# A change to a kernel

A Trainium2 kernel in raw Bass. Each change is traced through the code before it is run; then its result is given, and at the end why.

## The inputs

From the reference program:

~~~python
D_MODEL = 1024
BATCH = 1
SEQ = 512
DEPTH = 1
CHUNK = 64
Q_BLOCK = 128
PLE_DIM = 256
EPS = 1e-6
NEG_INF = -1e30
MLA_HEADS = 8
MLA_Q_RANK = 256
MLA_KV_RANK = 128
MLA_NOPE = 64
MLA_ROPE = 32
MLA_QK = MLA_NOPE + MLA_ROPE
MLA_V = 64
ROPE_THETA = 10000.0
DIFF_HEADS = 4
DIFF_QK = 64
DIFF_V = 2 * DIFF_QK
MIX_WIDTH = MLA_HEADS * MLA_V + DIFF_HEADS * DIFF_V
NUM_BUCKETS = 32
MAX_DISTANCE = 1024
D_FF = 2816
CONV_WIDTH = 3
OFF_Q_LAT = 0
OFF_KV_LAT = OFF_Q_LAT + MLA_Q_RANK
OFF_K_ROPE = OFF_KV_LAT + MLA_KV_RANK
OFF_DIFF_Q = OFF_K_ROPE + MLA_ROPE
OFF_DIFF_K = OFF_DIFF_Q + DIFF_HEADS * 2 * DIFF_QK
OFF_DIFF_V = OFF_DIFF_K + DIFF_HEADS * 2 * DIFF_QK
IN_COLS = OFF_DIFF_V + DIFF_HEADS * DIFF_V
ATT_HEADS = 8
ATT_HEAD_DIM = 128
KV_LATENT = 256
IDX_HEADS = 8
IDX_DIM = 64
TOPK_MAX = 256
ATT_SCALE = ATT_HEAD_DIM ** -0.5
INDEX_SCALE = (IDX_HEADS ** -0.5) * (IDX_DIM ** -0.5)
DN_HEADS = 8
DN_DK = 128
DN_DV = 128
CONV_WIDTH_2 = 4
N_GROUPS = 4
EXPERT_TOPK = 2
def setup_inputs(seed=0):
    out = dict(first_inputs(seed))
    for name, value in second_inputs(seed + 1).items():
        if name != "x":
            out[name + "_2"] = value
    return out
def setup_inputs(seed=0):
    import zlib
    import numpy as np
    out = dict(_drawn_inputs(seed))
    spreads = {}
    factors = {'q_lat_norm_g': 4.518,
     'kv_lat_norm_g': 3.022,
     'mla_q_norm_g': 3.865,
     'mla_k_norm_g': 3.995,
     'lambda_q2': 7.09,
     'conv_b': 4.727,
     'ple_norm_g': 2.765,
     'b_ada_2': 3.912,
     'kv_norm_g_2': 22.82,
     'dn_norm_g_2': 22.091}
    for name, (base, spread) in spreads.items():
        noise = np.random.default_rng([zlib.crc32(name.encode()), seed]).standard_normal(out[name].shape)
        drawn = base * np.exp(spread * noise) if base else spread * noise
        out[name] = jnp.asarray(drawn.astype(out[name].dtype))
    for name, factor in factors.items():
        out[name] = (out[name] * factor).astype(out[name].dtype)
    return out
~~~

## The kernel

This version passes the check below. Parts that the changes do not touch are left out, as marked.

~~~python
import math
from collections import Counter
from contextlib import ExitStack
import numpy as np
import concourse.bass as bass
from concourse import mybir
ALU = mybir.AluOpType
ACT = mybir.ActivationFunctionType
AX = mybir.AxisListType
F32 = mybir.dt.float32
I32 = mybir.dt.int32
P = 128
SEQ, D = 512, 1024
# ... lines 14 to 18 left out
DIFF_H, DIFF_QK, DIFF_V = 4, 64, 128
# ... lines 20 to 43 left out
BIG = -3e38
# ... lines 45 to 59 left out
CONSTS, N_CONST = layout([
# ... lines 61 to 63 left out
    ("cos", NT * 16), ("sin", NT * 16), ("chunk_mask", 512), ("causal_mask", 512),
# ... lines 65 to 73 left out
def shape_constants():
# ... lines 75 to 86 left out
    put("chunk_mask", diag)
# ... lines 88 to 112 left out
def build(nc, t, out):
    SC1 = [nc.dram_tensor("relative_bias_lines", (P, DIFF_H, 640), F32, kind="Internal").ap(),
# ... lines 115 to 117 left out
    with ExitStack() as ctx:
        def sem(name):
            return ctx.enter_context(nc.semaphore(name))
# ... lines 121 to 145 left out
        def const(name, *dims):
            a, n = CONSTS[name]
            v = cst[:, a:a + n]
            return v.rearrange("p (a b) -> p a b", a=dims[0]) if dims else v
# ... lines 150 to 155 left out
        ident = const("ident")
# ... lines 157 to 163 left out
        stat8 = tiny(16)
        neg_max = tiny(8)
# ... lines 166 to 168 left out
        eps_col, ln_eps_col = tiny(1), tiny(1)
# ... lines 170 to 200 left out
        diff_bias = S1["kT"].rearrange("p a b -> p (a b)")[:, 0:4 * 512].rearrange("p (a b) -> p a b", a=4)
        diff_o = S1["v"]
        diff_s = [S1["s"][:, j, :] for j in range(4)] + [S1["lat"].rearrange("p a b -> p (a b)")[:, j * SEQ:(j + 1) * SEQ]
# ... lines 204 to 217 left out
        S4 = areas([("yT", (8, SEQ)), ("dnT", (8, SEQ)), ("q", (HG, SEQ)), ("k", (HG, SEQ)), ("v", (HG, SEQ)),
                    ("z", (NT, HG * DH))]
                   + [(n, (HG, P)) for n in ("tmp", "decay", "A", "AT", "qk", "qkT", "k_tail", "k_bg", "v_b",
                                             "X", "XT", "L0", "L1", "u", "wT", "state")]
# ... lines 222 to 240 left out
        yb = place(CONSTS["chunk_mask"][0], 2, D)
# ... lines 242 to 266 left out
        wide = flat_T[:, 928:928 + NT * 32].rearrange("p (a b) -> p a b", a=NT)
        picked = flat_T[:, 1152:1152 + 2 * NT * 32].rearrange("p (j a b) -> p j a b", j=2, a=NT)
        over_by = flat_T[:, 1408:1408 + EXPERTS * NT].rearrange("p (a b) -> p a b", a=EXPERTS)
        selected = flat_T[:, 1536:1536 + NT * 32].rearrange("p (a b) -> p a b", a=NT)
        slot_past = flat_T[:, 1088:1088 + BLOCKS]
        slot_hot = xg.rearrange("p (a b) -> p a b", a=2 * NT)
        pairs_of = place(M0 + 3 * D, EXPERTS, EXPERTS)
        assert BLOCKS == EXPERTS
        ints = ctx.enter_context(nc.sbuf_tensor("ints", [P, 3 * BLOCKS + SPARE + 1], I32))
        slot_token = ints[:, 0:BLOCKS]
        order_i = ints[:, BLOCKS:2 * BLOCKS + SPARE]
        slot_to = ints[:, 2 * BLOCKS + SPARE:3 * BLOCKS + SPARE]
        spare_i = ints[:, 3 * BLOCKS + SPARE:3 * BLOCKS + SPARE + 1]
        banks = [ctx.enter_context(nc.psum_tensor(f"bank{i}", [P, 512], F32)) for i in range(8)]
        dve_full, dve_free = sem("dve_ring_full"), sem("dve_ring_free")
        act_full, act_free = sem("act_ring_full"), sem("act_ring_free")
        loaded = sem("inputs_loaded")
        x_loaded = sem("x_loaded")
        p_loaded = sem("p_loaded")
        ln_loaded = sem("ln_rows_loaded")
        ln2_loaded = sem("ln_rows_2_loaded")
        route_loaded = sem("route_weights_loaded")
        w_full = [sem(f"weights_in_slot{i}") for i in range(SLOTS)]
        w_free = sem("weights_used_early")
# ... lines 291 to 297 stand in the diff
        to_pe = sem("dve_to_pe")
        to_pool, from_pool = sem("dve_to_pool"), sem("pool_to_pe")
        line_out, bias_in = sem("bias_line_written"), sem("bias_loaded")
        x_spilled = sem("x_rows_written")
        expand_loaded = sem("expansion_weights_loaded")
        items = []
        def w3(ap):
            return ap.rearrange("(k p) n -> p k n", p=P)
        def item(name, *loads):
            items.append((name, loads))
        def slot_view(n, k, width, extra=0):
            return place(ring + (n % SLOTS) * SLOT + extra, k, width)
        def add(name, src, k, width):
            n = len(items)
            item(name, (slot_view(n, k, width), w3(src)))
        W = {k: v[0] if len(v.shape) > 2 or k.startswith("w_") else v for k, v in t.items()}
        for name, a, b in (("lat", 0, LAT), ("dq", LAT, LAT + 512), ("dk", LAT + 512, LAT + 1024),
                           ("dv", LAT + 1024, LAT + 1536)):
            add(name, W["w_in"][:, a:b], KD, b - a)
        for c in range(12):
            add("ada", W["w_ada_2"][:, c * 512:(c + 1) * 512], KD, 512)
        for c in range(2):
            add("out", W["w_out"][:, c * 512:(c + 1) * 512], KD, 512)
# ... lines 321 to 363 left out
        mark = {}
        units = [(h, q) for h in range(8) for q in range(NT)]
        diff_units = [(h, q) for h in range(DIFF_H) for q in range(NT)]
# ... lines 367 to 399 left out
        xt_full, xt_taken, x_scaled = sem("x_turned"), sem("x_turned_taken"), sem("x_scaled")
        x_gathered = sem("x_gathered")
        x_back, x_grown = sem("x_rows_read_back"), sem("x_rows_times_alpha")
        mod_written, mod_back = sem("modulation_written"), sem("modulation_by_row")
        place_full = [sem(f"expert_weights_in_place{i}") for i in range(PLACES)]
        gate_full, up_full, silu_done, hb_ready = (sem(n) for n in ("gate_full", "up_full", "silu_done", "hidden"))
        ht_full, ht_taken, y_full = sem("hidden_turned"), sem("hidden_turned_taken"), sem("y_full")
        y0_taken, y1_taken = sem("y_left_taken"), sem("y_right_taken")
        y_stored = [sem(f"y_stored{i}") for i in range(2)]
        y_back = [sem(f"y_gathered{q}") for q in range(NT)]
        x_done, out_stored = sem("x_done"), sem("out_stored")
        tables_ready, experts_known = sem("tables_ready"), sem("experts_known")
        slots_known = sem("slots_known")
# ... lines 413 to 441 left out
        def _(pe):
            done = Counter()
            nxt = Counter()
            def bank(ring_name):
                n = done[ring_name]
# ... lines 447 to 450 left out
            def full(last, ring_name):
                done[ring_name] += 1
                last.then_inc(dve_full if ring_name == "dve" else act_full, 1)
            def taken(ring_name):
                pe.wait_ge(dve_free if ring_name == "dve" else act_free, done[ring_name])
# ... lines 456 to 461 left out
            def used(ring_name=None):
                item_done.append((dve_full, done["dve"]) if ring_name == "dve" else (act_full, done["act"]))
# ... lines 464 to 500 left out
            def biases():
                to_wait(to_pe)
                for h in range(DIFF_H):
# ... lines 504 to 508 left out
            def modulation_sums(c):
# ... lines 510 to 516 left out
                mark["ada", c] = done["act"]
            def modulation(c):
                pe.wait_ge(act_free, mark["ada", c])
# ... lines 520 to 541 left out
            def head_turns(G, width):
# ... lines 543 to 549 left out
                mark["heads", u] = done["act"]
            def expand(q):
                lq = [latT[:, k, q * P:(q + 1) * P] for k in range(3)]
                b = bank("dve")
                full(product(b[:, :], [(lq[k], wq[:, k, 0:512]) for k in range(2)]), "dve")
                b = bank("dve")
                full(product(b[:, 0:256], [(lq[k], wq[:, k, 512:768]) for k in range(2)]), "dve")
                for a in range(2):
                    b = bank("dve")
                    full(product(b[:, :], [(lq[2], wkv[:, 0, a * 512:(a + 1) * 512])]), "dve")
            expand(0)
            for q in range(NT):
                modulation_sums(2 * q)
                head_turns(8, QK)
                modulation(2 * q)
                modulation_sums(2 * q + 1)
                if q < NT - 1:
                    expand(q + 1)
                head_turns(8, QK)
                modulation(2 * q + 1)
            taken("act")
            def attention(name, qT, kT, K, v_of, out_of, pT):
                nbuf = pT.shape[1]
                def scores(n):
                    h, q = units[n]
# ... lines 575 to 580 stand in the diff
                    src = sbuf[:, n % 3, :]
                    turn("act", [src[:, k * P:(k + 1) * P] for k in range(q + 1)])
                    mark[name, "T", n] = done["act"]
                def values(h):
                    b = bank("dve")
                    pe.wait_ge(act_free, mark[name, "T", 4 * h + 3])
                    o = out_of(b, h)
                    for k in range(NT):
                        last = pe.matmul(o[:, k * P:SEQ], v_of(k, h), pT[:, h % nbuf, k, k * P:SEQ],
                                         start=(k == 0), stop=(k == NT - 1))
                    full(last, "dve")
                    mark[name, "PV", h] = done["dve"]
                sbuf = (S1 if name == "mla" else S3)["s"]
                N = len(units)
                scores(0)
                scores(1)
                for n in range(N + 1):
                    if n + 2 < N:
                        scores(n + 2)
                    if name == "mla" and n % 4 == 0 and n // 4 < 4:
                        modulation_sums(8 + n // 4)
                    if name == "mla" and n % 4 == 2 and n // 4 < 4:
                        modulation(8 + n // 4)
                    if n >= 1 and units[n - 1][1] == NT - 1:
                        values(units[n - 1][0])
                    if n < N:
                        turns(n)
                taken("dve")
            attention("mla", hT, S1["kT"], QK,
                      lambda k, h: S1["v"][:, k, h * 64:(h + 1) * 64],
                      lambda b, h: b[64 * (h % 2):64 * (h % 2) + 64, :], S1["pT"])
            for q in range(NT):
                head_turns2 = head_turns
                for _ in range(2):
                    to_wait(tp_ready)
                    u = nxt["unit"]
                    nxt["unit"] += 1
                    turn("act", [heads[:, u % 2, a * P:(a + 1) * P] for a in range(4)])
                    mark["heads", u] = done["act"]
            taken("act")
            def diff_scores(n):
                if n >= len(diff_units):
                    return
                h, q = diff_units[n]
                for m in range(2):
# ... lines 626 to 631 stand in the diff
                turn("act", [diff_s[2 * (n % 3)][:, k * P:(k + 1) * P] for k in range(q + 1)])
                mark["diff", "T", n] = done["act"]
            def diff_values(n):
                h, q = diff_units[n]
                b = bank("dve")
                pe.wait_ge(act_free, mark["diff", "T", n])
                full(product(b[:, 0:P], [(S1["pT"][:, n % 2, k, 0:P], S1["dv"][:, k, h * P:(h + 1) * P])
                                         for k in range(q + 1)]), "dve")
                mark["diff", "PV", n] = done["dve"]
            diff_scores(0)
            diff_scores(1)
            diff_scores(2)
# ... lines 644 to 652 stand in the diff
            taken("act")
            for c in range(2):
                by_token("dve", weights("out")[0], S1["yT"], 512)
                used("dve")
            mark["attention added"] = done["dve"]
            xnb = S2["xn"]
            turn_x(True)
            for a, n in ff_chunks:
                for name in ("gate", "up"):
                    by_feature("dve", weights(name)[0], hT, n // P)
                    used("dve")
            taken("dve")
            for c in range(2):
                open_banks = []
                for i, (k0, nk) in enumerate(down_parts):
                    w = weights("down")[0]
                    for q in range(NT):
                        if i == 0:
                            n = done["dve"] + q
                            pe.wait_ge(dve_free, n - 3)
                            open_banks.append(banks[n % 4])
                        for k in range(nk):
                            last = pe.matmul(open_banks[q][:, :], S2["act"][:, k0 + k, q * P:(q + 1) * P],
                                             w[:, k, :], start=(i == 0 and k == 0),
# ... lines 677 to 683 left out
                done["dve"] += 4
# ... lines 685 to 703 left out
            item_done[at_item] = (dve_full, done["dve"])
# ... lines 705 to 721 left out
            for q in range(NT):
                last = pe.matmul(b[:, q * 8:(q + 1) * 8], const("upper"), gdec[:, q, :], start=True, stop=True)
# ... lines 724 to 752 left out
            for g in range(2):
                for part in range(3):
                    w = weights("qkv")[0]
                    for i in range(4):
# ... lines 757 to 760 left out
                        if part:
                            to_wait(to_pe)
                            b = bank("act")
                            full(product(b[:, :], [(const("ones"), flat(S4[("tmp", "decay")[i % 2]]))]), "act")
# ... lines 765 to 779 left out
                for ch in range(NT):
                    cs = slice(ch * P, (ch + 1) * P)
                    if ch == 0:
                        to_wait(to_pe)
                        four("dve", lambda h: B["tmp"][:, h, :], lambda h: const("upper"))
# ... lines 785 to 790 left out
                    mark["AT", g, ch] = done["act"]
                    to_wait(to_pe)
                    for lv in range(6):
                        to_wait(from_pool)
                        turned_at = []
                        for half in HALVES:
                            if lv:
                                pe.wait_ge(dve_free, updated[half[0]])
                                turn("act", [B["X"][:, h, :] for h in half])
                            some("act", half, lambda h: B[f"L{lv % 2}"][:, h, :], lambda h: B["X"][:, h, :])
                            turned_at.append(done["act"])
                        mark["T", g, ch, lv] = done["act"]
# ... lines 803 to 805 left out
                        for half, at_ in zip(HALVES, turned_at):
# ... lines 807 to 811 left out
                            updated[half[0]] = done["dve"]
                        if lv == 2 and ch < NT - 1:
                            to_wait(to_pe)
                            four("dve", lambda h: B["tmp"][:, h, :], lambda h: const("upper"))
# ... lines 816 to 829 left out
            for c in range(2):
# ... lines 831 to 833 left out
                mark["branch", 2 * c] = done["dve"]
# ... lines 835 to 838 left out
                mark["branch", 2 * c + 1] = done["dve"]
# ... lines 840 to 848 left out
            def normal_rows_turned(q):
                to_wait(to_pe)
                mark["x normalised", q] = nxt[to_pe]
                for hf in range(2):
                    turn("dve", [x[:, q, (4 * hf + k) * P:(4 * hf + k + 1) * P] for k in range(4)])
                turned_at[q] = done["dve"]
# ... lines 855 to 872 left out
            mark["x normalised"] = nxt[to_pe]
            routed_rows(3)
            mark["routed"] = done["dve"]
            b = bank("dve")
            to_wait(to_pe)
            pe.matmul(b[:, 0:(NT + 1) * 32], const("upper_strict"), flat(both_and_none), start=True, stop=False)
            for r in range(NT):
                later = b[:, 32 * (r + 1):32 * (NT + 1)].rearrange("p (a b) -> p a b", b=32)
                last = pe.matmul(later, const("ones"), both[:, r:r + 1, :].to_broadcast([P, NT - r, 32]),
# ... lines 882 to 941 left out
        def _(dve):
            n_of = Counter()
            def V(ins, signal=None):
                signal = dve_step if signal is None else signal
                ins.then_inc(signal, 1)
                n_of[signal] += 1
                dve.wait_ge(signal, n_of[signal])
            def take():
                n = n_of["taken"]
                n_of["taken"] += 1
                dve.wait_ge(dve_full, n + 1)
                return banks[n % 4]
            def wait_next(s, n=1):
                n_of["w", s] += n
                dve.wait_ge(s, n_of["w", s])
            tt, ts, stt = dve.tensor_tensor, dve.tensor_scalar, dve.scalar_tensor_tensor
            def inner(v, n):
                return v[:, :, None].to_broadcast([P, v.shape[1], n])
            def over(v, g):
                return v[:, None, :].to_broadcast([P, g, v.shape[1]])
# ... lines 962 to 966 left out
            def norm_heads(dst, src, G, width, gain, sq, signal=None):
                sq = sq[:, 0:G * width].rearrange("p (g d) -> p g d", g=G)
                V(tt(sq, src, src, ALU.mult))
                V(dve.tensor_reduce(stat8[:, 0:G], sq, AX.X, ALU.add))
                scale_var(stat8[:, 0:G], width, EPS, var_ready)
                invert(stat8[:, 0:G])
                V(tt(dst, src, inner(stat8[:, 0:G], width), ALU.mult))
                V(tt(dst, dst, over(gain, G), ALU.mult), signal)
# ... lines 975 to 996 left out
            V(dve.memset(eps_col, EPS))
# ... lines 998 to 1004 left out
            def modulation(c):
                b = take()
                if c in (4, 5, 10, 11):
                    o = gate_rows[:, c // 10, (c % 2) * 512:(c % 2) * 512 + 512]
                    V(stt(o, b[:, :], 1.0, o, ALU.add, ALU.add), dve_free)
                else:
                    j = {0: 0, 1: 1, 3: 2, 4: 3}[c // 2]
                    V(stt(mod[:, j, (c % 2) * 4:(c % 2) * 4 + 4], b[:, 0:4], float(j % 2),
# ... lines 1013 to 1015 left out
            V(dve.tensor_copy(rel_wide[0:BUCKETS, :, :],
                              rel_table[0:BUCKETS, :, None].to_broadcast([BUCKETS, DIFF_H, P])), to_pe)
            for h in range(DIFF_H):
# ... lines 1019 to 1021 left out
            V(dve.tensor_reduce(first_of_32, ident.rearrange("p (a b) -> p b a", b=32)[:, 0, :], AX.X, ALU.add))
            V(dve.tensor_copy(cond_b, inner(cond, 32)), to_pe)
            V(ts(a_neg, a_neg, -1.0, None, ALU.mult))
            V(tt(lam[:, 2:3], lam[:, 0:1], lam[:, 1:2], ALU.subtract))
# ... lines 1026 to 1028 left out
            for a, w, o in ((0, Q_RANK, 0), (Q_RANK, KV_RANK, 4)):
                sq = square[:, 0:NT * w].rearrange("p (g d) -> p g d", g=NT)
                V(tt(sq, lat[:, :, a:a + w], lat[:, :, a:a + w], ALU.mult))
                V(dve.tensor_reduce(stat8[:, o:o + 4], sq, AX.X, ALU.add))
                scale_var(stat8[:, o:o + 4], w, EPS, var_ready if o else None)
            invert(stat8[:, 0:8])
            V(tt(lat[:, :, 0:Q_RANK], lat[:, :, 0:Q_RANK], inner(stat8[:, 0:4], Q_RANK), ALU.mult))
            V(tt(lat[:, :, Q_RANK:384], lat[:, :, Q_RANK:384], inner(stat8[:, 4:8], KV_RANK), ALU.mult), to_pe)
# ... lines 1037 to 1041 left out
            def rope(v, q, signal):
                c = over(const("cos", NT)[:, q, :], 8)
                s = over(const("sin", NT)[:, q, :], 8)
# ... lines 1045 to 1050 left out
                V(tt(t1, r[0], r[1], ALU.subtract))
                V(tt(t2, r[2], r[3], ALU.add), signal)
            def heads_free(u):
                if u >= 2 and ("heads", u - 2) in mark:
                    dve.wait_ge(act_full, mark["heads", u - 2])
            for q in range(NT):
# ... lines 1057 to 1059 left out
                V(dve.tensor_copy(v[:, 0:512], take()[:, :]), dve_free)
                V(dve.tensor_copy(v[:, 512:768], take()[:, 0:256]), dve_free)
                v = v.rearrange("p (g d) -> p g d", g=8)
                norm_heads(v, v, 8, QK, rows("mla_q_norm_g"), square)
                rope(v, q, tp_ready)
                heads_free(u + 1)
                v = heads[:, 1, :].rearrange("p (g d) -> p g d", g=8)
                for a in range(2):
                    b4 = take()[:, :].rearrange("p (a b) -> p a b", a=4)
                    V(dve.tensor_copy(v[:, 4 * a:4 * a + 4, 0:64], b4[:, :, 0:64]))
                    V(dve.tensor_copy(S1["v"][:, q, 256 * a:256 * a + 256].rearrange("p (a b) -> p a b", a=4),
                                      b4[:, :, 64:128]), dve_free)
                if q:
                    modulation(2 * q - 1)
                modulation(2 * q)
                V(dve.tensor_copy(v[:, :, 64:96], over(lat[:, q, 384:416], 8)))
                norm_heads(v, v, 8, QK, rows("mla_k_norm_g"), square)
                rope(v, q, tp_ready)
            modulation(2 * NT - 1)
            def attention(name, s, scale, bias_of, put):
                def score(n):
                    h, q = units[n]
                    w = (q + 1) * P
# ... lines 1083 to 1090 stand in the diff
                    r = row_sum[:, n % 4:n % 4 + 1]
                    V(dve.reciprocal(r, r))
                    V(ts(s[:, n % 3, 0:w], s[:, n % 3, 0:w], r, None, ALU.mult), p_ready)
                N = len(units)
                score(0)
                for n in range(N + 1):
                    if n + 1 < N:
                        score(n + 1)
                    if name == "mla" and n % 4 == 3 and n // 4 < 4:
                        modulation(8 + n // 4)
                    if n < N:
                        share(n)
                    if n >= 5 and (n - 5) % 4 == 0:
                        put(take(), (n - 5) // 4)
                put(take(), 7)
            def put_mla(b, h):
                o = slice(64 * (h % 2), 64 * (h % 2) + 64)
                V(dve.tensor_copy(S1["yT"][o, h // 2, :], b[o, :]), dve_free)
            attention("mla", S1["s"], QK ** -0.5, lambda q: const("chunk_mask")[:, 384 - q * P:512], put_mla)
            for q in range(NT):
                for j, (src, g) in enumerate(((S1["dq"], "diff_q_norm_g"), (S1["dk"], "diff_k_norm_g"))):
                    u = 8 + 2 * q + j
                    heads_free(u)
# ... lines 1114 to 1120 stand in the diff
                w = (q + 1) * P
                if n >= 3:
# ... lines 1123 to 1131 stand in the diff
            diff_score(0)
            diff_score(1)
            for n, (h, q) in enumerate(diff_units):
                if n + 2 < len(diff_units):
                    diff_score(n + 2)
                w, j = (q + 1) * P, 2 * (n % 3)
                wait_next(e_ready, 2)
                V(dve.reciprocal(row_sum[:, j:j + 2], row_sum[:, j:j + 2]))
                s0, s1 = diff_s[j][:, 0:w], diff_s[j + 1][:, 0:w]
                V(ts(s1, s1, row_sum[:, j + 1:j + 2], lam[:, 2:3], ALU.mult, ALU.mult))
                V(stt(s0, s0, row_sum[:, j:j + 1], s1, ALU.mult, ALU.subtract), p_ready)
                if n >= 1:
                    diff_out(n - 1)
            diff_out(len(diff_units) - 1)
            for q in range(NT):
                v = diff_o[:, q, :].rearrange("p (g d) -> p g d", g=4)
                norm_heads(v, v, 4, P, rows("diff_out_norm_g"), square, tp_ready)
            def add_to_x():
                for c in range(2):
                    for q in range(NT):
                        o = x[:, q, c * 512:(c + 1) * 512]
                        V(tt(o, o, take()[:, :], ALU.add), dve_free)
            add_to_x()
            norm_x(S2["xn"], flat(S2["conv"]), column("ffn_norm_g"))
            def conv(b, dst, taps_, w_col, bias, signal):
# ... lines 1157 to 1160 left out
                for back in range(1, taps_):
                    o = dst[:, back:SEQ]
                    V(stt(o, b[:, 0:SEQ - back], w_col(taps_ - 1 - back), o, ALU.mult, ALU.add),
                      signal if back == taps_ - 1 else None)
                V(dve.tensor_copy(stat8[:, 14:15], eps_col), dve_free)
# ... lines 1166 to 1195 left out
            V(dve.tensor_reduce(stat[:, 0:NT], sq, AX.X, ALU.add))
# ... lines 1197 to 1201 left out
            V(tt(u, sm[:, :, 328:336], over(rows("dt_bias_2"), NT), ALU.add))
# ... lines 1203 to 1205 left out
            V(stt(gdec, u, 0.0, au, ALU.max, ALU.add))
            V(tt(gdec, gdec, over(a_neg, NT), ALU.mult), to_pe)
# ... lines 1208 to 1215 left out
            for q in (1, 2, 3):
# ... lines 1217 to 1223 left out
                V(tt(sc, sc, const("causal_mask")[:, 384 - q * P:512], ALU.add))
                for _ in range(TOPK // 8):
                    V(dve.max(top8, sc))
                    V(dve.match_replace(sc, top8, sc, BIG))
                V(ts(S3["sel"][:, q - 1, 0:w], sc, BIG / 2, NEG, ALU.is_gt, ALU.mult))
            def put_dsa(b, h):
                V(dve.tensor_copy(S3["qT"][:, h, :], b[:, :]), dve_free)
            attention("dsa", S3["s"], DH ** -0.5,
                      lambda q: const("causal_mask")[:, 384 - q * P:512] if q == 0
                      else S3["sel"][:, q - 1, 0:(q + 1) * P], put_dsa)
            B = S4
            for g in range(2):
                gh = slice(g * HG, g * HG + HG)
                def result_norm(g, ch, step):
                    if step == 0:
                        V(tt(result_sq, result, result, ALU.mult))
                    if step == 1:
                        V(dve.tensor_reduce(stat8[:, 0:HG], result_sq, AX.X, ALU.add))
                        scale_var(stat8[:, 0:HG], P, EPS, var_ready)
                    if step == 2:
                        invert(stat8[:, 0:HG])
                    if step == 3:
                        V(tt(result, result, inner(stat8[:, 0:HG], P), ALU.mult))
                    if step == 4:
                        V(tt(result, result, over(rows("dn_norm_g_2"), HG), ALU.mult))
# ... lines 1249 to 1251 left out
                for part, name in enumerate("qkv"):
                    for i in range(4):
# ... lines 1254 to 1261 left out
                        if part:
                            wait_next(from_act)
                            V(dve.reciprocal(sq, sq))
                            V(stt(before, before, DH ** -0.5 if part == 1 else 1.0, sq, ALU.mult, ALU.mult))
                def decays_spread(ch):
                    V(dve.tensor_copy(B["tmp"], inner(gdec[:, ch, gh], P)), to_pe)
                def decays_differ(ch):
                    b = take()[:, :].rearrange("p (a b) -> p a b", a=HG)
                    V(tt(B["decay"], inner(gsum[:, ch, gh], P), b, ALU.subtract))
                    V(dve.tensor_copy(g_last[ch % 2], b[:, :, P - 1]), dve_free)
                def decays_bound(ch):
                    V(tt(tail, g_last[ch % 2], gsum[:, ch, gh], ALU.subtract))
                    V(ts(B["decay"], B["decay"], 0.0, None, ALU.min), to_act)
                def decays_end():
                    wait_next(from_act)
                    V(tt(B["decay"], B["decay"], over(const("lower"), HG), ALU.mult))
# ... lines 1278 to 1282 left out
                for ch in range(NT):
# ... lines 1284 to 1286 left out
                    V(tt(B["X"], B["A"], over(const("level0"), HG), ALU.mult))
                    V(tt(B["X"], over(ident, HG), B["X"], ALU.subtract))
                    dve.wait_ge(act_free, mark["AT", g, ch])
                    V(tt(B["XT"], B["AT"], over(const("level0_t"), HG), ALU.mult))
                    V(tt(B["XT"], over(ident, HG), B["XT"], ALU.subtract), to_pe)
                    b = take()[:, :].rearrange("p (a b) -> p a b", a=HG)
                    V(tt(B["qk"], b, B["decay"], ALU.mult))
                    V(dve.tensor_copy(stat8[:, 14:15], eps_col), dve_free)
                    V(dve.tensor_copy(stat8[:, 14:15], eps_col), to_pe)
# ... lines 1296 to 1300 left out
                    for lv in range(6):
                        for half in HALVES:
                            b = take()[:, 0:2 * P].rearrange("p (a b) -> p a b", a=2)
                            o = B["X" if lv < 5 else "XT"][:, half[0]:half[-1] + 1, :]
                            V(tt(o, o, b, ALU.subtract), dve_free)
# ... lines 1306 to 1316 left out
                    V(tt(B["v_b"], B["u"], b, ALU.subtract), dve_free)
# ... lines 1318 to 1345 left out
            def out2_added(q):
                for c in range(2):
                    o = x[:, q, c * 512:(c + 1) * 512]
                    V(tt(S5["tmp"], take()[:, :], gate_rows[:, 0, c * 512:(c + 1) * 512], ALU.mult), dve_free)
                    V(stt(o, o, ALPHA, S5["tmp"], ALU.mult, ALU.add), var_ready if c else None)
# ... lines 1351 to 1354 left out
            V(ts(rev, const("iota")[:, 0:8], -1.0, 16.0, ALU.mult, ALU.add))
            for j in range(2):
                V(ts(token_key[:, j * NT:(j + 1) * NT], const("token"), float(j * SEQ - EMPTY), None, ALU.add))
# ... lines 1358 to 1374 left out
            def first_max(hot_, v, m, width):
                V(dve.tensor_reduce(m, v, AX.X, ALU.max))
                V(tt(hot_, v, inner(m, width), ALU.is_equal))
                V(tt(hot_, hot_, over(rev[:, 0:width], NT), ALU.mult))
                V(dve.tensor_reduce(r_t, hot_, AX.X, ALU.max))
# ... lines 1380 to 1384 left out
            V(dve.tensor_reduce(e_in, selected.rearrange("p q (g e) -> p q e g", g=GROUPS), AX.X, ALU.add))
            first_max(hot[0], e_in, r_m1, 8)
            V(stt(e_in, hot[0], -1e30, e_in, ALU.mult, ALU.add))
# ... lines 1388 to 1394 left out
            V(stt(key, n_of_e, 32.0, const("key_bias"), ALU.mult, ALU.add))
            V(tt(pairs_of, over(key, EXPERTS), inner(key, EXPERTS), ALU.is_gt))
            V(dve.tensor_reduce(place_of, pairs_of, AX.X, ALU.add))
            V(ts(past, place_of, float(SINGLES), float(HALF), ALU.min, ALU.mult))
            V(stt(row_of, place_of, float(HALF), past, ALU.mult, ALU.add))
            V(ts(past, place_of, float(SINGLES), -float(HALF), ALU.is_ge, ALU.mult))
            V(ts(past, past, float(P), None, ALU.add))
            V(tt(jump, n_of_e, past, ALU.subtract))
            V(tt(over_by, inner(jump, NT), over(const("block_start")[:, 0:NT], EXPERTS), ALU.is_gt))
            V(dve.tensor_reduce(spare_n, over_by, AX.X, ALU.add))
            V(dve.tensor_tensor_scan(spare_end, const("ones")[:, 0:32], spare_n, 0.0, ALU.mult, ALU.add))
            V(tt(jump, spare_end, spare_n, ALU.subtract))
            V(stt(jump, jump, float(P), row_of, ALU.mult, ALU.subtract))
            V(stt(jump, jump, float(MAIN * P), past, ALU.add, ALU.subtract))
            V(tt(wide, rank, over(past, NT), ALU.is_ge))
            V(tt(wide, wide, over(jump, NT), ALU.mult))
            V(tt(wide, wide, rank, ALU.add))
            V(tt(wide, wide, over(row_of, NT), ALU.add))
            V(tt(picked, choice_all, wide[:, None, :, :].to_broadcast([P, 2, NT, 32]), ALU.mult))
            V(dve.tensor_reduce(dest_all, picked.rearrange("p j a b -> p (j a) b"), AX.X, ALU.add))
            N2 = 2 * NT
            V(tt(ge, over(const("block_start"), N2), inner(dest_all, BLOCKS + 1), ALU.is_le))
            V(dve.tensor_reduce(count, ge[:, :, 1:BLOCKS + 1], AX.X, ALU.add))
            V(tt(in_block, ge[:, :, 0:BLOCKS], ge[:, :, 1:BLOCKS + 1], ALU.subtract))
            V(tt(in_block, in_block, inner(token_key, BLOCKS), ALU.mult))
            V(stt(place_in, count, -float(P), dest_all, ALU.mult, ALU.add))
            V(tt(slot_hot, over(const("iota"), N2), inner(place_in, P), ALU.is_equal), to_pe)
            V(tt(pairs_of, over(place_of, EXPERTS), inner(const("iota")[:, 0:EXPERTS], EXPERTS), ALU.is_equal))
            V(tt(pairs_of, pairs_of, over(const("iota")[:, 0:EXPERTS], EXPERTS), ALU.mult))
            b = take()[:, 0:BLOCKS]
            V(ts(slot_past, b, float(SEQ - EMPTY), -float(SEQ), ALU.is_ge, ALU.mult))
            V(stt(slot_token, b, float(EMPTY), slot_past, ALU.add, ALU.add), slots_known)
            V(ts(slot_to, b, float(EMPTY), None, ALU.add), dve_free)
            V(dve.tensor_reduce(order_f[:, 0:EXPERTS], pairs_of, AX.X, ALU.add))
            o = pairs_of[:, 0:SPARE, :]
            V(tt(o, over(spare_end, SPARE), inner(const("iota")[:, 0:SPARE], EXPERTS), ALU.is_le))
            V(dve.tensor_reduce(order_f[:, EXPERTS:EXPERTS + SPARE], o, AX.X, ALU.add))
            V(ts(order_i, order_f, float(EXPERTS - 1), None, ALU.min), experts_known)
            V(dve.tensor_copy(spare_i, spare_end[:, EXPERTS - 1:EXPERTS]), tables_ready)
            V(tt(e_tmp[:, :, 0:4], logit[:, :, 0:4], inner(r_g, 4), ALU.subtract), to_act)
            V(tt(r_m2, r_m2, r_m1, ALU.subtract), to_act)
            def gates():
                wait_next(from_act)
                V(dve.tensor_reduce(r_g, e_tmp[:, :, 0:4], AX.X, ALU.add))
# ... lines 1439 to 1475 left out
            for q in range(NT):
                dve.wait_ge(x_grown, q + 1)
                dve.wait_ge(y_back[q], 16)
                V(stt(tail_y, y_of[:, 2 * q, :], gate_of[0][:, q:q + 1], x[:, q, :], ALU.mult, ALU.add))
                V(stt(x[:, q, :], y_of[:, 2 * q + 1, :], gate_of[1][:, q:q + 1], tail_y, ALU.mult, ALU.add), var_ready)
# ... lines 1481 to 1484 left out
        def _(act):
# ... lines 1486 to 1491 left out
            def take():
                n = n_of["taken"]
                n_of["taken"] += 1
                act.wait_ge(act_full, n + 1)
                return banks[4 + n % 4]
            def wait_next(s, n=1):
                n_of["w", s] += n
                act.wait_ge(s, n_of["w", s])
# ... lines 1500 to 1502 left out
            def spread_of(q, junk):
                wait_next(var_ready)
                mean, dev = stat[:, q:q + 1], stat[:, 4 + q:5 + q]
                C(act.activation(junk, x[:, q, :], ACT.Copy, scale=-1.0 / D, accum_out=mean))
                C(act.activation(junk, x[:, q, :], ACT.Square, bias=mean, accum_out=dev))
                C(act.activation(dev, dev, ACT.Sqrt, bias=ln_eps_col, scale=1.0 / D), std_ready)
            def copy_out(dst, src):
                C(act.activation(dst, src, ACT.Copy), act_free)
            act.wait_ge(loaded, 16 * n_loads)
            wait_next(to_act)
            C(act.activation(lam[:, 0:2], lam[:, 0:2], ACT.Exp))
            C(act.activation(a_neg, rows("a_log_2"), ACT.Exp))
            act.wait_ge(dve_free, 3)
            C(act.activation(cond, column("c_2"), ACT.Silu), from_act)
            root(stat[:, 0:NT])
            for name, w in (("lat", LAT), ("dq", 512), ("dk", 512), ("dv", 512)):
                for q in range(NT):
                    copy_out(S1[name][:, q, :], take()[:, 0:w])
            root(stat8[:, 0:8])
            def modulation_part(c):
                copy_out(ada_part[:, c % 2, :], take()[:, :])
            for q in range(NT):
                for j, dst in enumerate((hT, S1["kT"])):
                    modulation_part(2 * q + j)
                    root(stat8[:, 0:8])
                    for a in range(2):
                        copy_out(dst[0:QK, 4 * a:4 * a + 4, q * P:(q + 1) * P],
                                 take()[0:QK, :].rearrange("p (a b) -> p a b", a=4))
            def attention(name, s, pT):
# ... lines 1532 to 1538 stand in the diff
                def turned(n):
                    h, q = units[n]
                    if h >= nbuf and q == 0:
                        act.wait_ge(dve_full, mark[name, "PV", h - nbuf])
                    copy_out(pT[:, h % nbuf, 0:q + 1, q * P:(q + 1) * P],
                             take()[:, 0:(q + 1) * P].rearrange("p (a b) -> p a b", a=q + 1))
                N = len(units)
                for n in range(N + 1):
                    if n < N:
                        exp(n)
                    if n >= 1:
                        turned(n - 1)
                    if name == "mla" and n % 4 == 0 and n // 4 < 4:
                        modulation_part(8 + n // 4)
            attention("mla", S1["s"], S1["pT"])
            for q in range(NT):
                for j in range(2):
                    root(stat8[:, 0:8])
                    copy_out(hT[:, 4 * j:4 * j + 4, q * P:(q + 1) * P],
                             take()[:, :].rearrange("p (a b) -> p a b", a=4))
            for n in range(len(diff_units) + 1):
                if n < len(diff_units):
# ... lines 1561 to 1567 stand in the diff
                if n >= 1:
                    q = diff_units[n - 1][1]
                    if n >= 3:
                        act.wait_ge(dve_full, mark["diff", "PV", n - 3])
                    copy_out(S1["pT"][:, (n - 1) % 2, 0:q + 1, 0:P],
                             take()[:, 0:(q + 1) * P].rearrange("p (a b) -> p a b", a=q + 1))
            for q in range(NT):
                root(stat8[:, 0:4])
                copy_out(S1["yT"][:, 4:8, q * P:(q + 1) * P], take()[:, :].rearrange("p (a b) -> p a b", a=4))
            root(stat[:, 0:NT])
            for m in range(FT):
                wait_next(silu_in)
                C(act.activation(S2["act"][:, m, :], S2["conv"][:, m % 2, :], ACT.Silu), silu_out)
            root(stat[:, 0:NT])
            for i in range(8):
                if i >= 2:
                    act.wait_ge(sig_used, i - 1)
                C(act.activation(S2["sig"][:, i % 2, :], take()[:, :], ACT.Sigmoid), act_free)
                C(act.activation(stat8[:, 15:16], eps_col, ACT.Copy), sig_out)
            copy_out(S3["k_idx"], take()[:, :])
            for m in range(4):
                copy_out(S3["q_idx"][:, m, :], take()[:, :])
            root(stat[:, 0:NT])
            wait_next(to_act)
# ... lines 1592 to 1594 left out
            C(act.activation(au, au, ACT.Exp, scale=-1.0))
            C(act.activation(au, au, ACT.Ln, bias=const("ones")[:, 0:1]), from_act)
# ... lines 1597 to 1607 left out
            for g in range(2):
                for part, name in enumerate("qkv"):
                    for i in range(4):
                        if part:
                            C(act.activation(flat(B[("tmp", "decay")[i % 2]]), take()[:, :], ACT.Sqrt,
                                             bias=eps_col), act_free)
                            C(act.activation(stat8[:, 15:16], eps_col, ACT.Copy), from_act)
# ... lines 1615 to 1628 left out
                for ch in range(NT):
                    four_out(B["AT"])
                    for lv in range(6):
# ... lines 1632 to 1637 left out
                        if lv == 1 and ch:
                            root(stat8[:, 0:HG])
# ... lines 1640 to 1645 left out
                root(stat8[:, 0:HG])
                result_out(NT - 1)
            for c in range(2):
                for part in range(2):
                    for m in range(4):
                        j = 2 * c + part
                        if j:
                            act.wait_ge(dve_free, mark["branch", j - 1] - 3 + m)
                        C(act.activation(S5["sig"][:, m, :], take()[:, :], ACT.Sigmoid), act_free)
                        C(act.activation(stat8[:, 15:16], eps_col, ACT.Copy), sig_out)
# ... lines 1656 to 1661 left out
            def expert_block(n):
# ... lines 1663 to 1667 left out
                if n == MAIN - 1:
                    act.wait_ge(x_back, 16)
                    for q in range(NT):
                        C(act.activation(x[:, q, :], x[:, q, :], ACT.Copy, scale=2.0 ** 0.25), x_grown)
# ... lines 1672 to 1680 left out
        def _(pool):
            n_of = Counter()
            pool.wait_ge(dve_free, 3 + 2 * NT + 2 * DIFF_H)
            pool.dma_start(bias_line, bias_head).then_inc(line_out, 16)
            pool.wait_ge(line_out, 16)
            pool.wait_ge(dve_full, mark["mla", "PV", 7])
            for h in range(DIFF_H):
                src = bass.AP(tensor=bias_line.tensor, offset=h * 640 + 127,
                              ap=[[DIFF_H * 640 - 1, P], [1, 512]])
                pool.dma_start(diff_bias[:, h, :], src).then_inc(bias_in, 16)
            pool.wait_ge(dve_free, mark["attention added"])
# ... lines 1692 to 1696 left out
            for g in range(2):
                for ch in range(NT):
                    pool.wait_ge(act_free, mark["AT", g, ch])
                    for lv in range(6):
                        if lv >= 2:
                            pool.wait_ge(act_full, mark["T", g, ch, lv - 2])
                        mask = const("levels_t", 6)[:, lv, :][:, None, :].to_broadcast([P, HG, P])
                        pool.tensor_tensor(S4[f"L{lv % 2}"], S4["AT"], mask, ALU.mult).then_inc(from_pool, 1)
            pool.wait_ge(dve_full, mark["branch", 0])
# ... lines 1706 to 1711 left out
            for q in range(NT):
                pool.wait_ge(to_pe, mark["x normalised", q])
# ... lines 1714 to 1751 left out
        def _(sp):
# ... lines 1753 to 1764 left out
            place_free = [(dve_full, mark["branch", 0]), (dve_full, mark["branch", 2]), (dve_full, mark["branch", 3]),
                          item_done[len(items) - 3], item_done[len(items) - 2], (x_spilled, 16 * NT),
                          (to_pe, mark["x normalised"]), (to_pe, mark["x normalised"]), (dve_full, mark["routed"]),
                          item_done[len(items) - 1]]
            def load(i):
                at_ = place_of_load[i]
                if load_after[i] is None:
                    sp.wait_ge(*place_free[at_])
                    if PLACE_AT[at_] == work - NT * D:
                        sp.wait_ge(dve_full, mark["routed"])
# ... lines 1775 to 1827 left out
~~~

## The check

Each version is built for the chip and then run in the instruction-level simulator with its race detector on. The run must end, and the outputs must be finite and agree with the reference within bounds. A version can fail by a data race, a semaphore race, a deadlock, NaN or inf, wrong values, a read of memory that it has not written, or a refusal by the build. The simulator fills memory that was never written with NaN and refuses most reads of bytes that still belong to an earlier tile.

## Change 1, to the kernel above

~~~diff
--- before.py
+++ after.py
@@ -291,7 +291,7 @@
         dve_step, act_step, pool_step = sem("dve_step"), sem("act_step"), sem("pool_step")
         var_ready, std_ready = sem("variance_ready"), sem("deviation_ready")
         tp_ready = sem("rows_to_transpose_ready")
-        s_ready, e_ready, p_ready = sem("scores_masked"), sem("scores_exp"), sem("probabilities_ready")
+        e_ready, p_ready = sem("scores_exp"), sem("probabilities_ready")
         silu_in, silu_out = sem("conv_ready"), sem("silu_ready")
         sig_out, sig_used = sem("gates_ready"), sem("gates_used")
         to_act, from_act = sem("dve_to_act"), sem("act_to_dve")
@@ -575,6 +575,7 @@
                     b = bank("dve")
                     full(product(b[:, 0:(q + 1) * P], [(qT[0:K, h, q * P:(q + 1) * P],
                                                         kT[0:K, h, 0:(q + 1) * P])]), "dve")
+                    mark[name, "S", n] = done["dve"]
                 def turns(n):
                     h, q = units[n]
                     to_wait(p_ready)
@@ -626,6 +627,7 @@
                     b = bank("dve")
                     full(product(b[:, 0:(q + 1) * P], [(hT[64 * m:64 * m + 64, h, q * P:(q + 1) * P],
                                                         hT[64 * m:64 * m + 64, 4 + h, 0:(q + 1) * P])]), "dve")
+                    mark["diff", "S", n, m] = done["dve"]
             def diff_turns(n):
                 h, q = diff_units[n]
                 to_wait(p_ready)
@@ -644,9 +646,9 @@
             for n in range(17):
                 if n >= 1:
                     diff_values(n - 1)
+                diff_scores(n + 3)
                 if n < 16:
                     diff_turns(n)
-                diff_scores(n + 3)
             for q in range(NT):
                 to_wait(tp_ready)
                 turn("act", [diff_o[:, q, h * P:(h + 1) * P] for h in range(4)])
@@ -1083,8 +1085,8 @@
                     if n >= 3:
                         dve.wait_ge(act_full, mark[name, "T", n - 3])
                     b = take()
-                    V(stt(s[:, n % 3, 0:w], b[:, 0:w], -scale, bias_of(q), ALU.mult, ALU.subtract), dve_free)
-                    V(dve.tensor_reduce(neg_max[:, n % 4:n % 4 + 1], s[:, n % 3, 0:w], AX.X, ALU.min), s_ready)
+                    V(dve.tensor_tensor_reduce(s[:, n % 3, 0:w], b[:, 0:w], bias_of(q), -scale, -BIG, ALU.add, ALU.min,
+                                               neg_max[:, n % 4:n % 4 + 1]), dve_free)
                 def share(n):
                     w = (units[n][1] + 1) * P
                     wait_next(e_ready)
@@ -1114,7 +1116,7 @@
                     norm_heads(heads[:, j, 0:512].rearrange("p (g d) -> p g d", g=8),
                                src[:, q, :].rearrange("p (g d) -> p g d", g=8), 8, 64, rows(g), square, tp_ready)
             dve.wait_ge(bias_in, 16 * DIFF_H)
-            V(tt(diff_bias, diff_bias, over(const("chunk_mask"), DIFF_H), ALU.add))
+            V(stt(diff_bias, diff_bias, DIFF_QK ** 0.5, over(const("chunk_mask"), DIFF_H), ALU.mult, ALU.add))
             s = S1["s"]
             def diff_score(n):
                 h, q = diff_units[n]
@@ -1123,9 +1125,8 @@
                     dve.wait_ge(act_full, mark["diff", "T", n - 3])
                 for m in range(2):
                     j = 2 * (n % 3) + m
-                    V(stt(diff_s[j][:, 0:w], take()[:, 0:w], -DIFF_QK ** -0.5, diff_bias[:, h, 384 - q * P:512],
-                          ALU.mult, ALU.subtract), dve_free)
-                    V(dve.tensor_reduce(neg_max[:, j:j + 1], diff_s[j][:, 0:w], AX.X, ALU.min), s_ready)
+                    V(dve.tensor_tensor_reduce(diff_s[j][:, 0:w], take()[:, 0:w], diff_bias[:, h, 384 - q * P:512],
+                                               -DIFF_QK ** -0.5, -BIG, ALU.add, ALU.min, neg_max[:, j:j + 1]), dve_free)
             def diff_out(n):
                 h, q = diff_units[n]
                 V(dve.tensor_copy(diff_o[:, q, h * P:(h + 1) * P], take()[:, 0:P]), dve_free)
@@ -1532,7 +1533,7 @@
                 nbuf = pT.shape[1]
                 def exp(n):
                     w = (units[n][1] + 1) * P
-                    wait_next(s_ready)
+                    act.wait_ge(dve_free, mark[name, "S", n])
                     v = s[:, n % 3, 0:w]
                     C(act.activation(v, v, ACT.Exp, bias=neg_max[:, n % 4:n % 4 + 1], scale=-1.0,
                                      accum_out=row_sum[:, n % 4:n % 4 + 1]), e_ready)
@@ -1561,7 +1562,7 @@
                     w = (diff_units[n][1] + 1) * P
                     for m in range(2):
                         j = 2 * (n % 3) + m
-                        wait_next(s_ready)
+                        act.wait_ge(dve_free, mark["diff", "S", n, m])
                         v = diff_s[j][:, 0:w]
                         C(act.activation(v, v, ACT.Exp, bias=neg_max[:, j:j + 1], scale=-1.0,
                                          accum_out=row_sum[:, j:j + 1]), e_ready)
~~~

### Trace

1. The diff in order.
- Semaphore `s_ready` is deleted.
- PE `scores` records `mark[name, "S", n] = done["dve"]`, and `diff_scores` records `mark["diff", "S", n, m]`.
- In the PE diff loop, `diff_scores(n + 3)` moves ahead of `diff_turns(n)`.
- DVE `score`: the `stt` (which signalled `dve_free`) and the `tensor_reduce` (which signalled `s_ready`) become one `tensor_tensor_reduce`. It goes from a PSUM bank and a bias into `s[:, n % 3]` and `neg_max`, and signals `dve_free`.
- `diff_bias` becomes 8·bias + mask.
- `diff_score` gets the same fusion into `diff_s[j]` and `neg_max[:, j]`.
- ACT `exp`, in both forms, waits on `dve_free` at the mark.

2. Does the arithmetic survive? The old value is b·(-scale) - bias = -(scale·b + bias). With the instruction forming (in0 + in1)·(-scale), the new value is -(scale·b + scale·bias). In "mla" the bias is `chunk_mask`. In "dsa" it is `causal_mask` or `sel`, whose entries are 0 or `NEG` by `ALU.is_gt, ALU.mult`. Zero stays zero. A masked entry shrinks by 96^-0.5 ≈ 0.102 or 128^-0.5 ≈ 0.088. The lines that set `NEG` and the mask contents are left out. With a value on the order of the reference's -1e30, about 1e29 remains and the exponential is 0.

3. The diff bias is a real relative bias, so a factor would matter there. The `stt` now gives diff_bias·8 + mask, and `diff_score` multiplies by -1/8, so -(b/8 + bias + mask/8) results. 8 is a power of two, so the bias term is scaled exactly. The `stt` still follows `dve.wait_ge(bias_in, 16 * DIFF_H)` and runs before `diff_score(0)`. Scaling happens once, and the only printed readers are the `diff_score` slices. Correct.

4. Row extremum: `BIG = -3e38`, so `-BIG` is 3e38, finite in fp32 and a proper start for `ALU.min`. The minimum of the negated scores goes to `neg_max`. ACT computes exp(-v + neg_max), the same as before, and the diagonal entry of each row is unmasked, so the minimum is an ordinary number. The Trainium skill does not state the operand order of this builder. The printed arguments read as out, two inputs, scale, start, two ops, accumulator, and they are consistent with the intended formula.

5. Operand legality: in0 is a bank in PSUM; in1 is `chunk_mask`, `causal_mask`, `sel` or `diff_bias` in SBUF. The Trainium skill's PSUM page allows a Vector instruction at most one tensor input from PSUM, and there is exactly one. Outputs are fp32 in SBUF. Widths: q=0 gives 128 columns and 384:512; q=3 gives 512 and 0:512. They match.

6. Does `dve_free >= mark` mean that this very score was written? `full` raises `done["dve"]` once per bank. DVE takes in the same order and signals `dve_free` once per bank, always from DVE. In mla the PE order around n=2..4 is S4, modulation, S5, S6, values(0). DVE at n=3 does `score(4)` then `modulation(8)`; at n=4 `score(5)`; at n=5 `score(6)` then `put(take(), 0)`. The orders agree, so release number mark is the fused instruction for unit n. `V` makes DVE wait for each signal before its next instruction, so the increments are ordered.

7. Is `neg_max` covered by that same increment? Main result and accumulator come from one builder call that carries the signal. The Vector page says an accumulator op is two instructions at machine level. The completion signal is attached to the call; ACT's `accum_out=row_sum` with `e_ready` has the same shape. How the call places it is not printed, so some doubt remains, but no printed line puts the signal on the first half.

8. Are the marks defined when ACT is traced? The PE body comes first in the file, and ACT already reads `mark["diff", "PV", n - 3]` from it. For "diff", n runs 0..15 and m 0..1; `diff_scores` returns early only for n ≥ 16. For mla and dsa, `scores` covers 0..31: 0, 1, then n+2 < N. All keys exist for every name attention is called with. The PE call for "dsa" is in left-out lines, but `mark[name, "T", n - 3]` needs it too.

9. WAR on the buffers. `score(n)` waits `mark[name, "T", n - 3]` before writing `s[:, n % 3]`. `neg_max` slot n%4 was last read by exp(n-4). When DVE runs `score(n+1)`, `share(n-1)` has already waited for `e_ready` n, so exp(n-1) is done and exp(n-3) long done. In diff, `diff_score(n+2)` reuses the pair of unit n-1, whose `wait_next(e_ready, 2)` was passed in iteration n-1, and whose transposes are covered by "T", n-1. Closed.

10. PE reorder: does ring order change? `turn("act", …)` uses the other ring. The DVE ring sequence stays S0 S1 S2 | S3 | V0 S4 | V1 S5 …, and DVE takes score(0), score(1), score(2), score(3), out(0), score(4), out(1). It matches.

11. Can the reorder deadlock? T(n) now stands behind S(n+3). Four banks exist, so each bank needs the release four back.
- n=0: S3a is index 6 and needs index 2 (S1a); S3b needs index 3 (S1b). DVE releases both before any turn. T0 then needs p0, which needs score(2) (produced), e0 and nothing more.
- n=1: V0, index 8, needs index 4 (S2a) and ACT's copy of T0. ACT does that after exp(1), which needs only score(1). S4a needs index 5 (S2b); S4b needs index 6 (S3a). DVE takes S3 in iteration 1 after T0 has been issued.
- Middle n: S(n+3)a needs V(n-2) released, done by `diff_out(n-2)` in DVE iteration n-1. S(n+3)b needs S(n+2)a, released at the head of DVE iteration n, which waits for T(n-1) only. None of these waits needs T(n).
- End: n=13..15 have no new scores; n=16 has V15 only, and DVE takes it in the last `diff_out(15)`.
No cycle.

12. Did the old place of `diff_scores` protect data? It reads `hT` and writes its bank after `bank("dve")`. `pT[:, n % 2]` is guarded by ACT's wait on "PV", n-3, and by PE's `act_free` wait in `diff_values`. `diff_s` is read by T(n) after `to_wait(p_ready)`. Neither guard moved.

13. Deleted name: the four printed uses of `s_ready` (two signals, two waits) are gone, and one semaphore fewer is allocated. Left-out lines cannot be checked.

14. Weighing: no fault follows from the printed lines. The riskiest new access is ACT's read of `neg_max` and `s` behind `act.wait_ge(dve_free, mark[name, "S", n])`, closed by the fused instruction itself signalling `dve_free` in take order. The remaining risk lies in the builder's form of the fused instruction. The version is expected to pass.

Verdict before the run: it passes the check (chance of passing: 86 in 100).

### Result

The version passed the check. It also gave the right result on a Trainium2 chip.

## Why change 1 passed

A near version deadlocked:

~~~text
DeadlockException: Deadlock detected!
simulate(): machine quiescent with 26 timeline(s) still parked — deadlock:
  Core 0: DVE waits for ACT, ACT waits for DVE.
  The program has branches, so an instruction said to be still to come may never run.
  Core 0: DVE is stuck at I-7873 (Reciprocal, kernel.py:1140): scores_exp (Sem121) is 37 and must be >= 38. ACT I-12096 (Activation, kernel.py:15
~~~

From that version to this one (the hunks that bear on the fault; 4 others are left out):

~~~diff
--- before.py
+++ after.py
@@ -627,4 +628,5 @@
                     full(product(b[:, 0:(q + 1) * P], [(hT[64 * m:64 * m + 64, h, q * P:(q + 1) * P],
                                                         hT[64 * m:64 * m + 64, 4 + h, 0:(q + 1) * P])]), "dve")
+                    mark["diff", "S", n, m] = done["dve"]
             def diff_turns(n):
                 h, q = diff_units[n]
@@ -1127,5 +1128,4 @@
                     V(dve.tensor_tensor_reduce(diff_s[j][:, 0:w], take()[:, 0:w], diff_bias[:, h, 384 - q * P:512],
                                                -DIFF_QK ** -0.5, -BIG, ALU.add, ALU.min, neg_max[:, j:j + 1]), dve_free)
-                V(dve.tensor_copy(stat8[:, 14:15], eps_col), s_ready)
             def diff_out(n):
                 h, q = diff_units[n]
@@ -1563,5 +1563,5 @@
                     for m in range(2):
                         j = 2 * (n % 3) + m
-                        wait_next(s_ready)
+                        act.wait_ge(dve_free, mark["diff", "S", n, m])
                         v = diff_s[j][:, 0:w]
                         C(act.activation(v, v, ACT.Exp, bias=neg_max[:, j:j + 1], scale=-1.0,
~~~

The easiest place to break was the DVE-to-ACT count in the differential attention. ACT waits inside `for m in range(2):`, so each unit needs two passes.

The near version had `V(dve.tensor_copy(stat8[:, 14:15], eps_col), s_ready)` at the level of `for m`, outside its body: one increment per unit against two `wait_next(s_ready)`. After the 32 mla units, DVE in iteration n=2 has run `diff_score` 0 to 4, so five increments let ACT do five exponentials. `scores_exp` is then 32 + 5 = 37, while `wait_next(e_ready, 2)` needs 32 + 6 = 38, exactly the message. DVE sits before the Reciprocal and ACT waits for its sixth increment.

The passing version has no separate count. Each fused instruction increments `dve_free`, and `act.wait_ge(dve_free, mark["diff", "S", n, m])` names that bank's own release. PE sets the mark inside its m loop, and DVE takes the banks in that order. `V` waits after every increment, so reaching the mark means that score and minimum are complete. The deciding rule comes from the code: where each wait asks for one increment more, as `wait_next(s_ready)` does, waits and increments must match per unit. That the fused instruction's one signal also covers `neg_max` is supported by the clean race-detector run and the right chip result, not by a printed rule.

The trace in hindsight. The forecast was right. Step 6 decided it, with steps 8, 10 and 11 for mark keys, ring order and bank cycles; their counts recompute.

Step 4 is false in "the diagonal entry of each row is unmasked": in dsa for q of 1 to 3, `sel` gives 0 only to keys that `match_replace` set to `BIG`, and nothing printed forces the diagonal among them. A selected key supplies the ordinary minimum instead.

Step 2 rested on left-out values of `NEG` and the masks, step 4 on the builder's operand order, step 7 on where the signal sits, step 13 on unseen uses of `s_ready`. The pass settles these for this build and these inputs. The near version's failure, one increment for two waits, was not weighed, since change 1 never had it.

To carry over. When two DVE instructions are fused and their separate ready semaphore is moved or dropped, count increments and waits per loop trip, inner loop included, on both engines. If a shared ring semaphore replaces it, check that the mark is recorded per bank and that the consumer takes banks in the producer's order.
